# A change to a kernel

A Trainium2 kernel in raw Bass. Each change is traced through the code before it is run; then its result is given, and at the end why.

## The inputs

From the reference program:

~~~python
D_MODEL = 1024
BATCH = 1
SEQ = 256
DEPTH = 2
CHUNK = 64
Q_BLOCK = 128
ROPE_THETA = 500000.0
NORM_EPS = 1e-6
N_MIXERS = 2
DA_HEADS = 8
DA_HEAD_DIM = D_MODEL // (2 * DA_HEADS)
DA_ROT = DA_HEAD_DIM // 4
MLA_HEADS = 16
MLA_Q_RANK = 384
MLA_KV_RANK = 256
MLA_NOPE = 64
MLA_ROPE = 32
MLA_V = 64
FFN_HIDDEN = 2816
CONV_WIDTH = 3
N_DA_LAYERS = (DEPTH + N_MIXERS - 1) // N_MIXERS
N_MLA_LAYERS = DEPTH // N_MIXERS
N_CONV_LAYERS = (DEPTH + N_MIXERS - 1) // N_MIXERS
N_ATTN_LAYERS = DEPTH // N_MIXERS
N_HEADS = 16
N_KV_HEADS = 4
HEAD_DIM = D_MODEL // N_HEADS
GROUP = N_HEADS // N_KV_HEADS
WINDOW = 128
BLOCK = 128
NEG_INF = -1e30
N_BUCKETS = 32
MAX_DISTANCE = 128
PEER_HEADS = 8
N_KEYS = 128
N_EXPERTS = N_KEYS * N_KEYS
PEER_TOPK = 16
QUERY_DIM = 256
SUB_DIM = QUERY_DIM // 2
PEER_CHUNK = 128
RMS_EPS = 1e-6
_drawn_inputs = setup_inputs
def setup_inputs(seed=0):
    out = dict(first_inputs(seed))
    for name, value in second_inputs(seed + 1).items():
        if name != "x":
            out[name + "_2"] = value
    return out
def setup_inputs(seed=0):
    import zlib
    import numpy as np
    out = dict(_drawn_inputs(seed))
    spreads = {}
    factors = {'attn_norm_g': 2.85,
     'ffn_norm_g': 4.421,
     'da_subln_g': 4.836,
     'mla_q_norm_g': 8.0,
     'mla_kv_norm_g': 8.0,
     'ffn_conv_b': 4.578,
     'final_norm_g': 4.127,
     'attn_norm_g_2': 8.0,
     'attn_sink_2': 8.0,
     'rel_bias_2': 8.0,
     'ffn_norm_g_2': 8.0,
     'peer_w_q_2': 3.814,
     'peer_subkeys_2': 3.816,
     'peer_u_2': 4.225,
     'peer_v_2': 3.794,
     'final_norm_g_2': 2.879}
    for name, (base, spread) in spreads.items():
        noise = np.random.default_rng([zlib.crc32(name.encode()), seed]).standard_normal(out[name].shape)
        drawn = base * np.exp(spread * noise) if base else spread * noise
        out[name] = __import__('jax').numpy.asarray(drawn.astype(out[name].dtype))
    for name, factor in factors.items():
        out[name] = (out[name] * factor).astype(out[name].dtype)
    return out
~~~

## The kernel

This version passes the check below. Parts that the changes do not touch are left out, as marked.

~~~python
from contextlib import ExitStack
import numpy as np
import concourse.bass as bass
from concourse import mybir
ALU = mybir.AluOpType
ACT = mybir.ActivationFunctionType
AX = mybir.AxisListType
F32 = mybir.dt.float32
F32R = mybir.dt.float32r
U32 = mybir.dt.uint32
P = 128
T = 256
TT = T // P
# ... lines 14 to 28 left out
BLK = 1024
RING = 4
# ... lines 31 to 78 left out
HOTS = 4
# ... lines 80 to 85 left out
def program(nc, I, consts, hot, laid_columns, laid_rows, out):
# ... lines 87 to 114 left out
    landed, slot_sum = {}, [0] * RING
    for b in range(at[0]):
        slot_sum[b % RING] += 16
        landed[b] = slot_sum[b % RING]
# ... lines 119 to 127 left out
        B = plan[f"peer{layer}"][0]
        return B + i if i < LEAD else B + 2 * i - 1
    def v_block(layer, i):
        B = plan[f"peer{layer}"][0] + LEAD
# ... lines 132 to 134 left out
    with ExitStack() as ctx:
# ... lines 136 to 148 left out
        raw = sb("raw", [P, RING, BLK])
        hi_at = here[0]
        hi = sb("hi", [P, RING, BLK], F32R)
        lo_at = here[0]
        lo = sb("lo", [P, RING, BLK], F32R)
        xl_at = here[0] + KD * T * 4
        xx = sb("xx", [P, 2, KD, T], F32R)
        xh, xl = xx[:, 0], xx[:, 1]
# ... lines 157 to 159 left out
        early = sb("early", [P, RING, BLK], F32, offset=hi_at)
# ... lines 161 to 171 left out
        PS = ctx.enter_context(nc.psum_tensor("PS", [P, 8, 512], F32))
# ... lines 173 to 190 left out
        def lead_row(layer, j):
            if j < 16:
                s = (plan[f"peer{layer}"][0] + LEAD + j // 4) % RING
                return early[:, s, (j % 4) * T:(j % 4 + 1) * T]
# ... lines 195 to 200 left out
        def S(name):
            if name not in sems:
                sems[name] = ctx.enter_context(nc.semaphore(name))
            return sems[name]
        raw_in = [S(f"raw_in{i}") for i in range(RING)]
# ... lines 206 to 210 left out
        xt_hi, xt_lo = S("xt_hi"), S("xt_lo")
# ... lines 212 to 226 left out
        nmax = small[:, 64:96].rearrange("p (s t) -> p s t", t=TT)
        twice = small[:, 96:128].rearrange("p (s t) -> p s t", t=TT)
# ... lines 229 to 250 left out
        da.S, da.PT = view(12288, 16, 384), view(18432, 4, 384)
# ... lines 252 to 268 left out
        mla.S, mla.PT = view(17728, 16, 384), view(23872, 8, 384)
# ... lines 270 to 287 left out
        gqa.S, gqa.PT = view(7168, 16, 512), view(23552, 4, 512)
# ... lines 289 to 302 left out
        def new_pairs(a, s):
            last = a.need(min(s + 2, a.nsub - 1))
            return range(0 if s == 0 else a.need(min(s + 1, a.nsub - 1)) + 1, last + 1)
# ... lines 306 to 326 left out
        seltmp = [view(8192, TT * PH, TOPK, TOPK), view(4096, TT * PH, TOPK, TOPK)]
        rows_end = view(28416, 2, TT, PH, TOPK)
        G = view(0, P, T)
        cbuf = view(12288, 2, 4, T)
        sil = view(14336, 2, 2 * T)
        prod = view(15360, 2, 2 * T)
        cvC, cvU, cvZ = view(12288, KD, T), view(14336, KD, T), view(16384, KD, T)
        cvY = view(18432, 2, 4, T)
        xt = {}
        n = 0
        for name, kcs in (("n0", 8), ("oda", 8), ("n1", 8), ("n2", 8), ("mcq", 3), ("mck", 2), ("omla", 8), ("n3", 8),
                          ("n4", 8), ("n5", 8), ("n6", 8), ("ogqa", 8), ("n7", 8)):
            xt[name] = (n, kcs)
            n += kcs
        norms = {}
        for i, (name, adds, j) in enumerate((("n0", 0, 0), ("n1", 4, 0), ("n2", 8, 1), ("n3", 12, 1), ("f0", 16, 2), ("n4", 20, 2),
                                             ("n5", 24, 3), ("n6", 28, 4), ("n7", 32, 4), ("f1", 36, 5))):
            norms[name] = (i, adds, j)
        BEHIND = ("n0", "n2", "n6")
        xadds = {"da_wo": 0, "down0": 4, "mla_wo": 8, "down1": 12, "cout": 20, "peer0": 24, "gqa_wo": 28,
                 "peer1": 32}
        quarters = [(t, slice(h * 512, (h + 1) * 512)) for t in range(TT) for h in range(2)]
        tcopies = {"da_qkv": 0, "mla_in": 6, "mla_uq": 8, "mla_ukv": 11, "gqa_qkv": 15}
        aux_at, aux_bank = {}, {}
        N_PARAMS = 7
        def bias_heads(engine, n):
            for x in range(3):
                src = bass.AP(dtab.tensor, 4 * n * 512 + P * (2 - x), [[1, P], [512, 4], [1, P]])
                engine.dma_start(gbias[:, x, 4 * n:4 * n + 4, :], src).then_inc(S(f"bias_in{n}"), 16)
        block = ctx.enter_context(nc.Block())
        @block.tensor
        def _(pe):
            aux_free = []
            acc_free = {}
            bank_free = {}
            def aux(key, free, bank=None):
                n = len(aux_free)
                b = 4 + n % 4 if bank is None else bank
                for s, v in bank_free.get(b, []):
                    pe.wait_ge(s, v)
                bank_free[b] = free
                aux_free.append(free)
                aux_at[key], aux_bank[key] = n + 1, b
                return b
            def acc_ready(g):
                for s, v in acc_free.get(g - 2, []):
                    pe.wait_ge(s, v)
            fresh = [None]
            def input_ready(kc):
                if fresh[0] is not None:
                    pe.wait_ge(xt_lo, fresh[0] + kc + 1)
            def mm3(o, ah, al, bh, bl, start, stop):
                pe.matmul(o, ah, bh, start=start, stop=False)
                pe.matmul(o, ah, bl, start=False, stop=False)
                return pe.matmul(o, al, bh, start=False, stop=stop)
            def rows_group(B, G0, per, ncol, k0=0, ex=0, behind=None):
                pair = 2 * (G0 % 2)
                kc, last = k0, k0 + sum(per) - 1
                for b, m in enumerate(per):
                    pe.wait_ge(lo_made, made(B + b) + ex)
                    s = (B + b) % RING
                    for j in range(m):
                        input_ready(kc)
                        for t in range(TT):
                            w = slice(j * ncol, (j + 1) * ncol)
                            ts = slice(t * P, (t + 1) * P)
                            i = mm3(PS[:, pair + t, 0:ncol], xh[:, kc, ts], xl[:, kc, ts], hi[:, s, w],
                                    lo[:, s, w], kc == k0, kc == last)
                        kc += 1
                    i.then_inc(split_used, 1)
                    if behind:
                        behind(b)
                fresh[0] = None
            def cols_group(B, G0, ex=0):
                pair = 2 * (G0 % 2)
                for b in range(4):
                    pe.wait_ge(lo_made, made(B + b) + ex)
                    s = (B + b) % RING
                    for j in range(2):
                        kc = 2 * b + j
                        input_ready(kc)
                        for n in range(4):
                            w = slice(j * 512 + n * P, j * 512 + (n + 1) * P)
                            i = mm3(PS[:, pair + n // 2, (n % 2) * T:(n % 2 + 1) * T], hi[:, s, w], lo[:, s, w],
                                    xh[:, kc, :], xl[:, kc, :], kc == 0 and n % 2 == 0, kc == 7 and n % 2 == 1)
                    i.then_inc(split_used, 1)
                fresh[0] = None
            def paired_group(B, G0, ex=0):
                pair = 2 * (G0 % 2)
                for b in range(4):
                    pe.wait_ge(lo_made, made(B + b) + ex)
                    s = (B + b) % RING
                    for j in range(4):
                        kc = 4 * (b // 2) + j
                        input_ready(kc)
                        for n in range(2):
                            w = slice(j * T + n * P, j * T + (n + 1) * P)
                            i = mm3(PS[:, pair + b % 2, n * T:(n + 1) * T], hi[:, s, w], lo[:, s, w],
                                    xh[:, kc, :], xl[:, kc, :], kc == 0 and n == 0, kc == 7 and n == 1)
                    i.then_inc(split_used, 1)
                fresh[0] = None
            def wide(name, ah, al, kcs, within={}):
                B, G0 = plan[name]
                def part(kc, t, h):
                    ts = slice(t * P, (t + 1) * P)
                    w = slice(h * 512, (h + 1) * 512)
                    s = (B + kc) % RING
                    return mm3(PS[:, 2 * ((G0 + h) % 2) + t, :], ah[:, kc, ts], al[:, kc, ts], hi[:, s, w],
                               lo[:, s, w], kc == 0, kc == kcs - 1)
                early = RING if name in ("down0", "down1", "cout") else 0
                first = 0 if name == "cout" else 1
                if not early:
                    acc_ready(G0)
                acc_ready(G0 + first)
                for kc in range(early):
                    pe.wait_ge(lo_made, made(B + kc))
                    for t in range(TT):
                        part(kc, t, first)
                if early:
                    acc_ready(G0 + 1 - first)
                for kc in range(kcs - 2):
                    if kc in within:
                        within[kc]()
                    pe.wait_ge(lo_made, made(B + kc))
                    input_ready(kc)
                    for t in range(TT):
                        for h in (1 - first,) if kc < early else (0, 1):
                            i = part(kc, t, h)
                    i.then_inc(split_used, 1)
                if name in ("down0", "down1"):
                    pe.wait_ge(S("act_lo"), 11 * (int(name[-1]) + 1))
                for t in range(TT):
                    for h in range(2):
                        for kc in (kcs - 2, kcs - 1):
                            if t == 0 and h == 0:
                                pe.wait_ge(lo_made, made(B + kc))
                                input_ready(kc)
                            i = part(kc, t, h)
                            if t and h:
                                i.then_inc(split_used, 1)
                        if not (t and h):
                            i.then_inc(part_summed, 1)
                fresh[0] = None
                for h in range(2):
                    acc_free[G0 + h] = [(x_new, xadds[name] + 3 + h)]
            def turn(name, src, js=None, ready=None, bank=None):
                base, kcs = xt[name]
                for j in range((kcs + 1) // 2) if js is None else js:
                    ks = [k for k in (2 * j, 2 * j + 1) if k < kcs]
                    b = aux((name, j), [(xt_lo, base + ks[-1] + 1)], bank() if bank else None)
                    for s, v in ready(j) if ready else ():
                        pe.wait_ge(s, v)
                    for k in ks:
                        for t in range(TT):
                            c = ((k % 2) * 2 + t) * P
                            i = pe.transpose(PS[:, b, c:c + P], src(t, k), ident)
                    i.then_inc(aux_full, 1)
            def norm(name):
                base, kcs = xt[name]
                b = [aux((name, j), [(xt_lo, base + 2 * j + 2)]) for j in range(4)]
                adds = norms[name][1]
                src = X if name in BEHIND else XS
                for t in range(TT):
                    if name not in BEHIND:
                        pe.wait_ge(xs_made, 4 * norms[name][2] + 2 * t + 2)
                    elif adds:
                        pe.wait_ge(x_new, adds - 3 + 2 * t + 1)
                    else:
                        pe.wait_ge(S(f"x_in{t}"), 16)
                    for k in range(KD):
                        c = ((k % 2) * 2 + t) * P
                        i = pe.transpose(PS[:, b[k // 2], c:c + P], src[:, t, k * P:(k + 1) * P], ident)
                        if t and k % 2:
                            i.then_inc(aux_full, 1)
                fresh[0] = base
            def turn_heads(a, js, bank):
                ao = S(f"{a.name}_o_read")
                turn("o" + a.name, lambda t, k: a.O[:, t, k * P:(k + 1) * P], js,
                     lambda j: [(ao, (8 * j + 7) // 7 + 1)], bank)
            def attention(a, groups):
                nm = a.name
                aq, ak, am, aw, ap, av = (S(f"{nm}_{x}") for x in
                                          ("qT_made", "kT_made", "max_made", "w_made", "pT_made", "values_made"))
                rows = S(f"{nm}_rows_ready")
                count = [0]
# ... lines 512 to 514 left out
                def pair(j):
# ... lines 516 to 535 left out
                def turn_weights(s):
                    pe.wait_ge(aw, s + 1)
                    b = aux((nm, "p", s), [(ap, s + 1)], bank())
                    for n, (_, _, c) in enumerate(a.blocks):
                        i = pe.transpose(PS[:, b, n * P:(n + 1) * P], a.S[:, s, c:c + P], ident)
                    i.then_inc(aux_full, 1)
                def values(s):
# ... lines 543 to 546 left out
                    for t in range(TT):
                        ks = [(n, kt) for n, (qt, kt, _) in enumerate(a.blocks) if qt == t]
# ... lines 549 to 560 left out
                def pairs(s):
                    for j in new_pairs(a, s) if s < a.nsub else ():
                        pair(j)
# ... lines 564 to 584 left out
                def rest(first, paired=False):
                    for s in range(first, a.nsub + 7):
                        step(s, paired and s == first)
# ... lines 588 to 591 left out
            def peer(layer):
# ... lines 593 to 596 left out
                def hidden(i, ex=0, exa=0):
# ... lines 598 to 603 left out
                    s = n % RING
                    both = PS[:, 6 + i % 2, :].rearrange("p (c t) -> p c t", c=2)
                    for k in range(KD):
                        if i == LEAD and k % 2 == 0:
                            pe.wait_ge(S("x_low"), 4 * layer + k // 2 + 1)
                        pe.matmul(both, hi[:, s, k * P:(k + 1) * P], xx[:, :, k, :], start=k == 0, stop=False)
                    for k in range(KD):
                        m = pe.matmul(both[:, 0, :], lo[:, s, k * P:(k + 1) * P], xh[:, k, :], start=False, stop=k == KD - 1)
                    m.then_inc(split_used, 1)
                def values(i, ex=0, exa=0):
# ... lines 614 to 616 left out
                    s = n % RING
                    for t in range(TT):
                        for h in range(2):
                            ts = slice(t * P, (t + 1) * P)
                            w = slice(h * 512, (h + 1) * 512)
                            m = mm3(PS[:, 2 * ((G0 + h) % 2) + t, :], Ah[:, i % 2, ts], Al[:, i % 2, ts],
                                    hi[:, s, w], lo[:, s, w], i == 0, i == P - 1)
# ... lines 624 to 646 left out
            def routing(layer):
# ... lines 648 to 669 left out
                def lead(j):
                    n = u_block(layer, j)
                    s = n % RING
# ... lines 673 to 691 left out
                for m, (what, inc) in enumerate((((1, 0), 1), ((2,), 1))):
                    pe.wait_ge(S("sel_made"), 3 * layer + (2, 3)[m])
                    b = aux((wq, "sel", m), [(S("sel_turned"), 2 * layer + m + 1)])
                    for x, w in enumerate(what):
# ... lines 696 to 698 left out
                def batch(b, first=False):
                    bk = 4 + (n0 + b) % 4
                    if first:
# ... lines 702 to 712 left out
                for b in range(-1, 64):
                    if b >= 0:
                        batch(b, first=b < 4)
                    for n, at_b in enumerate(LEAD_AFTER):
# ... lines 717 to 721 left out
                aux_bank[(wq, "last")] = 4 + (n0 + 60) % 4
            tcopy = (S("copied_act"), S("copied_dve"))
            def rows_linear(name, groups, after=()):
                B, G0 = plan[name]
                for g, (per, ncol, k0) in enumerate(groups):
                    acc_ready(G0 + g)
                    rows_group(B, G0 + g, per, ncol, k0)
# ... lines 729 to 757 left out
            fresh[0] = xt["oda"][0]
            wide("da_wo", xh, xl, KD)
            def ffn(layer, nm):
# ... lines 761 to 766 left out
                base = 11 * layer
                g = 2
                with pe.Fori(0, 4, 1) as it:
                    for g in (2, 3):
                        pe.wait_ge(done, base + g - 1 + it * 2)
                        paired_group(B + 4 * g, G0 + g, it * 8)
                pe.wait_ge(done, base + 9)
                paired_group(B + 40, G0 + 10)
                for g in (9, 10):
                    acc_free[G0 + g] = [(done, base + g + 1)]
# ... lines 777 to 795 left out
            fresh[0] = xt["omla"][0]
            wide("mla_wo", xh, xl, KD, {2: lambda: turn_heads(mla, (3,), lambda: 4)})
# ... lines 798 to 806 left out
            for layer in range(2):
                if layer:
# ... lines 809 to 822 left out
                    fresh[0] = xt["ogqa"][0]
                    wide("gqa_wo", xh, xl, KD, {2: lambda: turn_heads(gqa, (3,), lambda: 4)})
# ... lines 825 to 828 left out
        def _(act):
            cp = nc.scalar
            def split(B, size=BLK, ex=0):
                s = B % RING
                act.wait_ge(raw_in[s], landed[B] + 4 * ex)
                if B >= RING:
                    act.wait_ge(split_used, B - RING + 1 + ex)
                cp.activation(hi[:, s, 0:size], raw[:, s, 0:size], ACT.Copy).then_inc(hi_made, 1)
# ... lines 837 to 841 left out
            def turned(name, gain, first=0, ks=None):
                base, kcs = xt[name]
                for k in range(kcs) if ks is None else ks:
# ... lines 845 to 848 left out
                    cp.activation(xh[:, first + k, :], PS[:, b, (k % 2) * T:(k % 2 + 1) * T], ACT.Copy,
                                  scale=sc).then_inc(xt_hi, 1)
            def norm(name, gain=None):
# ... lines 852 to 862 left out
                for q, (t, w) in enumerate(quarters):
# ... lines 864 to 882 left out
            def two_norms(gain):
# ... lines 884 to 891 left out
                for q, (t, w) in enumerate(quarters):
# ... lines 893 to 908 left out
            def attention(a):
                nm = a.name
                w_all = P * len(a.blocks)
                def soft(s):
                    act.wait_ge(S(f"{nm}_twice_made"), s + 1)
                    if s >= 5:
                        act.wait_ge(S(f"{nm}_w_made"), s - 4)
                    for t, c, w in a.segs:
                        cp.activation(a.hb[:, s % 5, c:c + w], a.S[:, s, c:c + w], ACT.Exp, scale=-2.0,
                                      bias=twice[:, s, t:t + 1]).then_inc(S(f"{nm}_guess_made"), 1)
                    act.wait_ge(S(f"{nm}_guess_made"), 2 * s + 2)
                    for t, c, w in a.segs:
                        cp.activation(a.S[:, s, c:c + w], a.S[:, s, c:c + w], ACT.Tanh, scale=-1.0,
                                      bias=nmax[:, s, t:t + 1]).then_inc(S(f"{nm}_tanh_made"), 1)
# ... lines 923 to 963 left out
                def rest(first):
                    for s in range(first, a.nsub + (11 if a is da else 6)):
# ... lines 966 to 1041 left out
            def ffn(layer, nm, gain):
                norm(nm, gain)
                B, G0 = plan[f"up{layer}"]
                base = 11 * layer
# ... lines 1046 to 1053 left out
                def silu(g, it=0):
                    act.wait_ge(S("conv_made"), 4 * (base + g) + 4 + it * 8)
                    cp.activation(sil[:, g % 2, :], cbuf[:, g % 2, 0:2, :].rearrange("p a b -> p (a b)"),
                                  ACT.Tanh, scale=0.5).then_inc(S("silu_made"), 1)
                def hi_out(g, it=0):
                    act.wait_ge(S("prod_made"), base + g + 1 + it * 2)
# ... lines 1060 to 1086 left out
            def rows_linear(name, groups, dst, after=(), normed=None):
                B, G0 = plan[name]
                ends = []
                for per, ncol, _ in groups:
# ... lines 1091 to 1144 left out
            for g in range(6):
# ... lines 1146 to 1156 left out
                else:
                    if g == 5:
                        splits_to(plan["cout"][0] + RING)
# ... lines 1160 to 1163 left out
            def routing(layer):
# ... lines 1165 to 1182 left out
                def lead(j):
# ... lines 1184 to 1186 left out
                    bk = j % 4 if j < LEAD - 1 else aux_bank[(wq, "last")]
# ... lines 1188 to 1205 left out
                for b in range(-1, 64):
                    if b >= 0:
                        batch(b)
                    for n, at_b in enumerate(LEAD_AFTER[:-2]):
# ... lines 1210 to 1212 left out
            def peer(layer, lead):
# ... lines 1214 to 1228 left out
                for p in range(RING):
# ... lines 1230 to 1233 left out
                with act.Fori(0, (LEAD - 2) // 4, 1) as it:
                    for p in range(4):
                        lead_high(p + 2, it * 4)
                        split(M + p + RING, BLK, it * 4)
                p0 = LEAD - 2
                with act.Fori(0, (P - LEAD - 2) // 2, 1) as it:
                    for x in range(2):
                        split(M + p0 + RING + 2 * x, BLK, it * 4)
                        gelu(LEAD + x, it * 2)
                        split(M + p0 + RING + 2 * x + 1, BLK, it * 4)
# ... lines 1244 to 1277 left out
            for n, (t, w) in enumerate(((0, slice(0, D)),) + tuple(quarters[2:])):
# ... lines 1279 to 1282 left out
        def _(dve):
            V = nc.vector
            chain = [0]
            step = S("dve_step")
            def link(ins):
                chain[0] += 1
                ins.then_inc(step, 1)
                dve.wait_ge(step, chain[0])
            def last(instructions):
                for ins in instructions:
                    chain[0] += 1
                    ins.then_inc(step, 1)
                dve.wait_ge(step, chain[0])
            def split(B, size=BLK, ex=0):
                s = B % RING
                dve.wait_ge(hi_made, made(B) + ex)
                V.tensor_tensor(lo[:, s, 0:size], raw[:, s, 0:size], hi[:, s, 0:size].bitcast(F32),
                                ALU.subtract).then_inc(lo_made, 1)
            def rsqrt(ms, root, out, tmp):
                link(V.reciprocal(out, root))
                link(V.scalar_tensor_tensor(tmp, out, -0.5, out, ALU.mult, ALU.mult))
                link(V.tensor_tensor(tmp, tmp, ms, ALU.mult))
                return V.scalar_tensor_tensor(out, tmp, 1.5, out, ALU.add, ALU.mult)
            def exp_small(x, n, ni, r, p):
                link(V.tensor_scalar(x, x, -87.0, 88.0, ALU.max, ALU.min))
                link(V.tensor_scalar(n, x, 1.0 / float(np.log(2.0)), 12582912.0, ALU.mult, ALU.add))
                link(V.tensor_scalar(n, n, 12582912.0, None, ALU.subtract))
                link(V.scalar_tensor_tensor(r, n, -0.693359375, x, ALU.mult, ALU.add))
                link(V.scalar_tensor_tensor(r, n, 2.12194440054690583e-4, r, ALU.mult, ALU.add))
                terms = [1.0]
                for k in range(1, 9):
                    terms.append(terms[-1] / k)
                link(V.tensor_scalar(p, r, terms[8], None, ALU.mult))
                for k in range(7, 0, -1):
                    link(V.scalar_tensor_tensor(p, p, terms[k], r, ALU.add, ALU.mult))
                link(V.tensor_scalar(p, p, 1.0, None, ALU.add))
                link(V.tensor_scalar(n, n, 127.0, None, ALU.add))
                link(V.tensor_copy(ni, n))
                link(V.tensor_scalar(ni, ni, 23, None, ALU.logical_shift_left))
                link(V.tensor_tensor(x, p, ni.bitcast(F32), ALU.mult))
            nxt = [0]
            def splits_to(B):
                while nxt[0] < B:
                    split(nxt[0], sizes.get(nxt[0], BLK))
                    nxt[0] += 1
            def turned(name, gain, first=0, ks=None):
                base, kcs = xt[name]
                for k in range(kcs) if ks is None else ks:
                    b = aux_bank[(name, k // 2)]
                    dve.wait_ge(xt_hi, base + min(k - k % 2 + 2, kcs))
                    src = PS[:, b, (k % 2) * T:(k % 2 + 1) * T]
                    xhk = xh[:, first + k, :].bitcast(F32)
                    if gain is None:
                        i = V.tensor_tensor(xl[:, first + k, :], src, xhk, ALU.subtract)
                    else:
                        g = pT[:, gain + k:gain + k + 1] if isinstance(gain, int) else gain
                        i = V.scalar_tensor_tensor(xl[:, first + k, :], src, g, xhk, ALU.mult, ALU.subtract)
                    i.then_inc(xt_lo, 1)
            def mean(name, t):
                i, adds, j = norms[name]
                dve.wait_ge(sq_made, 4 * i + 2 * t + 2)
                V.tensor_scalar(ss[:, 4 + t:5 + t], ss[:, 2 * t:2 * t + 1], ss[:, 2 * t + 1:2 * t + 2], EPS, ALU.add,
                                ALU.add).then_inc(ms_made, 1)
            def root(name, t):
                i, adds, j = norms[name]
                dve.wait_ge(rt_made, 2 * i + t + 1)
                rsqrt(ss[:, 4 + t:5 + t], ss[:, 6 + t:7 + t], rstd[:, t:t + 1], rstd[:, 2 + t:3 + t]).then_inc(S("rstd_made"), 1)
            def scaled(name, t):
                i, adds, j = norms[name]
                dve.wait_ge(S("rstd_made"), 2 * i + t + 1)
                if name == "f1":
                    dve.wait_ge(S("gain_in"), 32)
                    for w in ((slice(0, 512), slice(512, D)) if t else (slice(0, D),)):
                        V.scalar_tensor_tensor(XS[:, t, w], X[:, t, w], rstd[:, t:t + 1], fing[:, w], ALU.mult,
                                               ALU.mult).then_inc(S("final_made"), 1)
                else:
                    V.tensor_scalar(XS[:, t, 0:512], X[:, t, 0:512], rstd[:, t:t + 1], None, ALU.mult).then_inc(xs_made, 1)
            def add_x(name, B_end, then, gain):
                _, G0 = plan[name]
                if "peer" in name:
                    dve.wait_ge(S("x_back"), 16 * (int(name[-1]) + 1))
                for q, (t, w) in enumerate(quarters):
                    if q < 3:
                        dve.wait_ge(part_summed, 3 * list(xadds).index(name) + q + 1)
                    else:
                        mean(then, 0)
                        if "peer" not in name:
                            root(then, 0)
                        dve.wait_ge(split_used, B_end)
                    V.tensor_tensor(X[:, t, w], X[:, t, w], PS[:, 2 * ((G0 + q % 2) % 2) + t, :], ALU.add).then_inc(x_new, 1)
                if then in BEHIND:
                    turned(then, gain)
                    mean(then, 1)
                    if "peer" in name:
                        root(then, 0)
                    root(then, 1)
                    return
                if "peer" in name:
# ... lines 1381 to 1441 left out
            def rope(x1, x2, cos, sin, t1, t2, o1=None, o2=None):
                last([V.tensor_tensor(t1, x1, sin, ALU.mult), V.tensor_tensor(t2, x2, sin, ALU.mult)])
                o1, o2 = (x1 if o1 is None else o1), (x2 if o2 is None else o2)
                last([V.tensor_tensor(o1, x1, cos, ALU.mult), V.tensor_tensor(o2, x2, cos, ALU.mult)])
                last([V.tensor_tensor(o1, o1, t2, ALU.subtract), V.tensor_tensor(o2, o2, t1, ALU.add)])
            def clear_keys(a):
                v = vda if a is da else vback
                last([V.memset(a.kT[0][P // 2:P, :, :], 0.0), V.memset(a.kT[1][0:P // 2, :, :], 0.0),
                      V.memset(v[:, :, :, a.e:a.e + 1], 1.0)])
            def attention(a):
                nm = a.name
                cols = a.segs[-1][1] + a.segs[-1][2]
                def largest(s):
# ... lines 1455 to 1458 left out
                    for t, c, w in a.segs:
                        extra = gbias[:, 1 - t:3 - t, s, :] if a is gqa else mask[:, 2 * P - w:2 * P].unsqueeze(1)
                        k = w // P if a is gqa else 1
                        V.tensor_tensor_reduce(a.S[:, s, c:c + w].rearrange("p (k n) -> p k n", k=k),
                                               PS[:, b, c:c + w].rearrange("p (k n) -> p k n", k=k), extra, -1.0,
                                               neg_sinks[:, s:s + 1] if a is gqa else 3.0e38, ALU.add, ALU.min,
                                               nmax[:, s, t:t + 1]).then_inc(S(f"{nm}_max_made"), 1)
                def begin(s):
                    dve.wait_ge(S(f"{nm}_tanh_made"), 2 * s + 2)
                    dve.wait_ge(S(f"{nm}_comp_made"), s + 1)
# ... lines 1469 to 1474 left out
                def head_out(h):
# ... lines 1476 to 1480 left out
                    last([V.tensor_scalar(da.otmp[:, t, :], o[:, t, 0, 0:a.e], rden[:, 2 * h, t:t + 1], None, ALU.mult) for t in range(TT)])
# ... lines 1482 to 1507 left out
                def step(s, between=None):
# ... lines 1509 to 1525 left out
                    if a is gqa and s == a.nsub:
                        dve.wait_ge(S("gqa_max_made"), 2 * GQA_H)
                        V.tensor_tensor(sink_e.rearrange("p (s t) -> p s t", t=TT), nmax, sinks.unsqueeze(2).to_broadcast([P, GQA_H, TT]),
# ... lines 1529 to 1533 left out
                    for b, at_s in enumerate(PARTS_AT[nm]):
                        if at_s == s:
                            part_out(b)
                def rest(first):
                    for s in range(first, a.nsub + (8 if a is da else 4)):
                        step(s)
                    close()
                def close():
                    oview = a.O.rearrange("p t (h e) -> p t h e", e=a.e)
                    if a is da:
# ... lines 1544 to 1550 left out
                        for j in range(3):
                            hs = slice(2 * j, 2 * j + 2)
# ... lines 1553 to 1606 left out
            def rope_heads(half, t):
# ... lines 1608 to 1611 left out
                part = heads[:, t, :, 8 * half:8 * half + 8, :]
                t1, t2 = (da.tmp[:, c, t].rearrange("p (x g) d -> p x g d", x=2) for c in range(2))
                rope(part[:, :, :, 0:R], part[:, :, :, R:2 * R], cos, sin, t1, t2)
# ... lines 1615 to 1645 left out
            def ffn(layer):
                B, G0 = plan[f"up{layer}"]
                base = 11 * layer
                W = W_FFN + layer * 8 * FT
                def conv(g, back, it=0):
                    tap = 2 - back
                    done = S("conv_a") if back == 1 else S("conv_b")
                    if g < 10:
                        dve.wait_ge(done, 4 * (base + g) + 4 + it * 8)
                    for n in range(4):
                        if g == 10 and n % 2 == 0:
                            dve.wait_ge(done, 4 * (base + g) + n + 2)
# ... lines 1658 to 1662 left out
                def prod_out(g, it=0):
                    dve.wait_ge(S("conv_made"), 4 * (base + g) + 4 + it * 8)
                    dve.wait_ge(S("silu_made"), base + g + 1 + it * 2)
                    gate = cbuf[:, g % 2, 0:2, :].rearrange("p a b -> p (a b)")
                    V.scalar_tensor_tensor(sil[:, g % 2, :], sil[:, g % 2, :], 1.0, gate, ALU.add, ALU.mult).then_inc(S("gate_made"), 1)
                    dve.wait_ge(S("gate_made"), base + g + 1 + it * 2)
                    V.scalar_tensor_tensor(prod[:, g % 2, :], sil[:, g % 2, :], 0.5, cbuf[:, g % 2, 2:4, :].rearrange("p a b -> p (a b)"),
                                           ALU.mult, ALU.mult).then_inc(S("prod_made"), 1)
                def lo_out(g, it=0):
                    dve.wait_ge(S("act_hi"), base + g + 1 + it * 2)
# ... lines 1673 to 1675 left out
                def read(g, it=0):
                    dve.wait_ge(S("conv_made"), 4 * (base + g) + 4 + it * 8)
# ... lines 1678 to 1704 left out
            def rows_linear(name, groups, dst, after=(), normed=None):
                B, G0 = plan[name]
                ends = []
                for per, ncol, _ in groups:
# ... lines 1709 to 1725 left out
            def scaled_part(x, c0, c1):
                m = slice(2 * x, 2 * x + 2)
# ... lines 1728 to 1784 left out
            for g in range(6):
# ... lines 1786 to 1791 left out
                half = slice(4 * (g % 2), 4 * (g % 2) + 4)
                if g in (2, 3):
# ... lines 1794 to 1801 left out
                    last([V.scalar_tensor_tensor(cvZ[:, k, 1:T], cvU[:, k, 0:T - 1], pT[:, W_CONV2 + k:W_CONV2 + k + 1],
                                                 cvZ[:, k, 1:T], ALU.mult, ALU.add) for k in ks])
                    last([V.scalar_tensor_tensor(cvZ[:, k, 0:T - 1], cvU[:, k, 1:T], pT[:, W_CONV2 + 2 * KD + k:W_CONV2 + 2 * KD + k + 1],
                                                 cvZ[:, k, 0:T - 1], ALU.mult, ALU.add) for k in ks])
                if g >= 4:
                    if g == 5:
                        splits_to(plan["cout"][0] + RING - 1)
# ... lines 1809 to 1813 left out
                    if g == 5:
                        splits_to(plan["cout"][0] + RING)
# ... lines 1816 to 1818 left out
            def routing(layer):
                wq = f"wq{layer}"
                B, G0 = plan[wq]
                def top16(src, src2, vals, idx):
                    last([V.max(v[:, 0:8], s) for s, v in zip(src, vals)])
# ... lines 1824 to 1827 left out
                    last(ins)
                    last([V.max(v[:, 8:16], s2) for s2, v in zip(src2, vals)])
                    last([V.max_index(x[:, 8:16], v[:, 8:16], s2) for s2, v, x in zip(src2, vals, idx)])
# ... lines 1831 to 1847 left out
                last([V.tensor_copy(sif, siu)])
                for t in range(TT):
                    halves = sv[:, t].rearrange("p (h c) k -> p h c k", c=2)
                    n = WHOLE * TOPK
                    for lo_a, hi_a, nb, c0 in ((0, WHOLE, TOPK, 0), (WHOLE, TOPK, CUT, n)):
# ... lines 1853 to 1856 left out
                        last([ins])
# ... lines 1858 to 1866 left out
                last([V.tensor_copy(tpf, tpu)])
                for r, step_p, first in ((ra, TOPK, 0), (rb, CUT, WHOLE * TOPK - WHOLE * CUT)):
                    link(V.tensor_scalar(r, tpf, 1.0 / step_p, -first / step_p - (step_p - 1) / (2.0 * step_p), ALU.mult, ALU.add))
# ... lines 1870 to 1877 left out
                for c in range(2):
# ... lines 1879 to 1881 left out
                    last([V.scalar_tensor_tensor(seltmp[c][:, :, :, m], rows, float(m), keys[:, :, m:m + 1].to_broadcast([P, TT * PH, TOPK]),
# ... lines 1883 to 1893 left out
                last([V.tensor_reduce(wsum, tv, AX.X, ALU.add)])
                last([V.reciprocal(wsum, wsum)])
# ... lines 1896 to 1907 left out
                def batch(b, ex=0):
                    if b >= HOTS:
                        dve.wait_ge(aux_full, n0 + b - HOTS + 1 + ex)
                    first = oh[:, b % HOTS, 1, :].rearrange("p (t i) -> p t i", t=4)
                    chosen = selT[:, 1, bass.ds(4 * b + 4 * ex, 4)].unsqueeze(2).to_broadcast([P, 4, P])
                    V.tensor_tensor(first, iota4, chosen, ALU.is_equal).then_inc(hot, 1)
# ... lines 1914 to 1922 left out
            def peer(layer):
# ... lines 1924 to 1929 left out
                def x_low(n):
                    w = slice(2 * n, 2 * n + 2)
                    V.tensor_tensor(xl[:, w, :], xw[:, w, :], xh[:, w, :].bitcast(F32),
# ... lines 1933 to 1958 left out
                        split(M + p0 + 2 * x + 1, BLK, it * 4)
                add_parts(P - 2)
                split(B + 2 * P - 1)
                add_parts(P - 1)
                nxt[0] = B + 2 * P
                if layer == 0:
                    splits_to(B + 2 * P + 2)
                add_x(f"peer{layer}", B + 2 * P, *(("f1", None) if layer else ("n6", G_ATTN2)))
            routing(0)
            peer(0)
            clear_keys(gqa)
            B, G0 = plan["gqa_qkv"]
            copies = tcopies["gqa_qkv"]
            rows = S("gqa_rows_ready")
            def group_copy(g):
                dve.wait_ge(split_used, B + 4 * g + 4)
                dve.wait_ge(S("rstd_made"), 2 * norms["n6"][0] + 2)
                V.tensor_scalar(gqkv[:, 1, qkv_cols[g]:qkv_cols[g] + 512], PS[:, 2 * ((G0 + g) % 2) + 1, :], rstd[:, 1:2], None,
                                ALU.mult).then_inc(S("copied_dve"), 1)
            def both_copied(g):
                dve.wait_ge(S("copied_act"), copies + g + 1)
                dve.wait_ge(S("copied_dve"), copies + g + 1)
            one, rest = attention(gqa)
            splits_to(B + 8)
            group_copy(0)
            both_copied(0)
            last([V.tensor_copy(kdup[:, t], gqkv[:, t, D:D + GQA_KV * GQA_DH].rearrange("p (g d) -> p g d", d=GQA_DH)
                                .unsqueeze(2).to_broadcast([P, GQA_KV, 2, GQA_DH])) for t in range(TT)])
            V.tensor_copy(small[:, 5:6], neg_lam).then_inc(rows, 1)
            splits_to(B + 12)
            group_copy(1)
            both_copied(1)
            V.tensor_copy(small[:, 5:6], neg_lam).then_inc(rows, 1)
            for s in range(3):
                one(s)
            group_copy(2)
            both_copied(2)
            V.tensor_copy(small[:, 5:6], neg_lam).then_inc(rows, 1)
            rest(3)
            wide("gqa_wo", 8, "n7", G_FFN2 + KD)
            routing(1)
            peer(1)
        @block.gpsimd
        def _(pool):
            def attention(a):
                cols = a.segs[-1][1] + a.segs[-1][2]
                def double(s):
                    pool.wait_ge(S(f"{a.name}_max_made"), 2 * s + 2)
                    nc.gpsimd.tensor_scalar(twice[:, s, :], nmax[:, s, :], 2.0, None, ALU.mult).then_inc(S(f"{a.name}_twice_made"), 1)
                def plus_one(s):
                    pool.wait_ge(S(f"{a.name}_guess_made"), 2 * s + 2)
                    h = a.hb[:, s % 5, 0:cols]
                    nc.gpsimd.tensor_scalar(h, h, 1.0, None, ALU.add).then_inc(S(f"{a.name}_comp_made"), 1)
                double(0)
                for s in range(a.nsub):
                    if s + 1 < a.nsub:
                        double(s + 1)
                    plus_one(s)
            attention(da)
            attention(mla)
            for layer in range(2):
                if layer:
                    attention(gqa)
                a0 = layer * P
                pool.wait_ge(split_used, plan[f"wq{layer}"][0] + 16)
                for n in range(4):
                    w = slice(2 * n, 2 * n + 2)
                    nc.gpsimd.tensor_tensor(xw[:, w, :], xl[:, w, :].bitcast(F32), xh[:, w, :].bitcast(F32),
                                            ALU.add).then_inc(S("x_whole"), 1)
                pool.wait_ge(S("places_made"), layer + 1)
                st = seltmp[1]
                for m in range(DVE_KEYS, TOPK):
                    nc.gpsimd.tensor_scalar(st[:, :, :, m], tijf[:, 1].rearrange("p t h k -> p (t h) k"), float(m), None,
                                            ALU.is_equal).then_inc(S("keys_compared"), 1)
                pool.wait_ge(S("keys_compared"), (TOPK - DVE_KEYS) * (layer + 1))
                keys = sif.rearrange("p t (h c) k -> p (t h) c k", c=2)[:, :, 1, DVE_KEYS:]
                nc.gpsimd.tensor_tensor(st[:, :, :, DVE_KEYS:], st[:, :, :, DVE_KEYS:],
                                        keys.unsqueeze(2).to_broadcast([P, TT * PH, TOPK, TOPK - DVE_KEYS]),
                                        ALU.mult).then_inc(S("keys_picked"), 1)
                def lead_low(i, ex=0):
                    pool.wait_ge(S("lead_high"), LEAD * layer + i + 1 + ex)
                    if i >= 2:
                        pool.wait_ge(split_used, v_block(layer, i - 2) + 1 + ex)
                    g = G[:, bass.ds(i + ex, 1), :].rearrange("p a b -> p (a b)")
                    nc.gpsimd.tensor_tensor(Al[:, i % 2, :], g, Ah[:, i % 2, :].bitcast(F32), ALU.subtract).then_inc(S("a_made"), 1)
                def weigh(i, ex=0):
                    pool.wait_ge(S("gelu_made"), (P - LEAD) * layer + i - LEAD + 1 + ex)
                    pool.wait_ge(split_used, v_block(layer, i - 2) + 1 + 2 * ex)
                    s = i % 2
                    g = G[:, bass.ds(i + ex, 1), :].rearrange("p a b -> p (a b)")
                    nc.gpsimd.tensor_tensor(Af[:, s, :], gl[:, s, :], g, ALU.mult).then_inc(S("a_raw"), 1)
                    nc.gpsimd.tensor_tensor(Ah[:, s, :], gl[:, s, :], g, ALU.mult).then_inc(S("a_raw"), 1)
                    pool.wait_ge(S("a_raw"), 2 * ((P - LEAD) * layer + i - LEAD) + 2 + 2 * ex)
                    nc.gpsimd.tensor_tensor(Al[:, s, :], Af[:, s, :], Ah[:, s, :].bitcast(F32), ALU.subtract).then_inc(S("a_made"), 1)
                lead_low(0)
                lead_low(1)
                with pool.Fori(0, (LEAD - 2) // 2, 1) as it:
                    for i in (2, 3):
                        lead_low(i, it * 2)
                weigh(LEAD)
                with pool.Fori(0, (P - LEAD - 2) // 2, 1) as it:
# ... lines 2060 to 2063 left out
        def _(sp):
# ... lines 2065 to 2080 left out
            def block_in(B, src, ex=0, shape=None):
                s = B % RING
                if B >= RING:
                    if B - RING in leads:
                        sp.wait_ge(split_used, B - RING + 1)
                    else:
                        sp.wait_ge(lo_made, made(B - RING) + ex)
# ... lines 2088 to 2098 left out
            def wide(name, w, kcs):
                B = plan[name][0]
                for k in range(kcs):
                    block_in(B + k, w[k * P:(k + 1) * P, :])
            def ffn(layer):
# ... lines 2104 to 2106 left out
                def group(it):
                    for b in range(4):
                        s = (B + b) % RING
                        sp.wait_ge(lo_made, made(B + b - RING) + it * 4)
# ... lines 2111 to 2117 left out
            def even(name, w, groups, cols=None):
                B = plan[name][0]
                w = tiles(w)
                for g in range(groups):
                    c = 512 * (g if cols is None else cols[g])
                    for b in range(4):
                        if B + 4 * g + b == RING:
# ... lines 2125 to 2201 left out
    arrays, I = {}, {}
# ... lines 2203 to 2212 left out
        I[name] = nc.dram_tensor("in_" + name, a.shape, mybir.dt.from_np(a.dtype), kind="ExternalInput").ap()
# ... lines 2214 to 2229 left out
~~~

## The check

Each version is built for the chip and then run in the instruction-level simulator with its race detector on. The run must end, and the outputs must be finite and agree with the reference within bounds. A version can fail by a data race, a semaphore race, a deadlock, NaN or inf, wrong values, a read of memory that it has not written, or a refusal by the build. The simulator fills memory that was never written with NaN and refuses most reads of bytes that still belong to an earlier tile. The race detector takes semaphore waits and drains, with what follows from them, as order. Queue order serves between TensorE's matmuls and transposes, except in the row-tile case below; on another engine it does not order a compute instruction's write after an earlier compute instruction's read, whatever the distance. It also counts as data races, when nothing orders them, two engines on one PSUM bank and 32-partition quadrant, reads included; two matmuls from different row tiles of one tiling mode into one bank and quadrant; and two Pool instructions in which different Q7 cores both read or both write the same 16 partitions, the cores being counted from each operand's start partition. A wait on an engine's compute instruction covers its earlier compute instructions. Most reads of SBUF or PSUM bytes last written under another tensor's name are refused, padding included.

## Change 1, to the kernel above

~~~diff
--- before.py
+++ after.py
@@ -372,9 +372,21 @@
                 for s, v in acc_free.get(g - 2, []):
                     pe.wait_ge(s, v)
             fresh = [None]
-            def input_ready(kc):
+            def high_ready(kc):
+                if fresh[0] is not None:
+                    pe.wait_ge(xt_hi, fresh[0] + kc + 1)
+            def low_ready(kc):
                 if fresh[0] is not None:
                     pe.wait_ge(xt_lo, fresh[0] + kc + 1)
+            def turned_products(kc, places, start, stop):
+                high_ready(kc)
+                for n, (o, xhk, xlk, wh, wl, x_moves) in enumerate(places):
+                    for w in (wh, wl):
+                        pe.matmul(o, w if x_moves else xhk, xhk if x_moves else w, start=start(n) and w is wh, stop=False)
+                low_ready(kc)
+                for n, (o, xhk, xlk, wh, wl, x_moves) in enumerate(places):
+                    i = pe.matmul(o, wh if x_moves else xlk, xlk if x_moves else wh, start=False, stop=stop(n))
+                return i
             def mm3(o, ah, al, bh, bl, start, stop):
                 pe.matmul(o, ah, bh, start=start, stop=False)
                 pe.matmul(o, ah, bl, start=False, stop=False)
@@ -386,12 +398,10 @@
                     pe.wait_ge(lo_made, made(B + b) + ex)
                     s = (B + b) % RING
                     for j in range(m):
-                        input_ready(kc)
-                        for t in range(TT):
-                            w = slice(j * ncol, (j + 1) * ncol)
-                            ts = slice(t * P, (t + 1) * P)
-                            i = mm3(PS[:, pair + t, 0:ncol], xh[:, kc, ts], xl[:, kc, ts], hi[:, s, w],
-                                    lo[:, s, w], kc == k0, kc == last)
+                        w = slice(j * ncol, (j + 1) * ncol)
+                        i = turned_products(kc, [(PS[:, pair + t, 0:ncol], xh[:, kc, t * P:(t + 1) * P], xl[:, kc, t * P:(t + 1) * P],
+                                                  hi[:, s, w], lo[:, s, w], False) for t in range(TT)],
+                                            lambda n: kc == k0, lambda n: kc == last)
                         kc += 1
                     i.then_inc(split_used, 1)
                     if behind:
@@ -404,11 +414,10 @@
                     s = (B + b) % RING
                     for j in range(2):
                         kc = 2 * b + j
-                        input_ready(kc)
-                        for n in range(4):
-                            w = slice(j * 512 + n * P, j * 512 + (n + 1) * P)
-                            i = mm3(PS[:, pair + n // 2, (n % 2) * T:(n % 2 + 1) * T], hi[:, s, w], lo[:, s, w],
-                                    xh[:, kc, :], xl[:, kc, :], kc == 0 and n % 2 == 0, kc == 7 and n % 2 == 1)
+                        ws = [slice(j * 512 + n * P, j * 512 + (n + 1) * P) for n in range(4)]
+                        i = turned_products(kc, [(PS[:, pair + n // 2, (n % 2) * T:(n % 2 + 1) * T], xh[:, kc, :], xl[:, kc, :],
+                                                  hi[:, s, w], lo[:, s, w], True) for n, w in enumerate(ws)],
+                                            lambda n: kc == 0 and n % 2 == 0, lambda n: kc == 7 and n % 2 == 1)
                     i.then_inc(split_used, 1)
                 fresh[0] = None
             def paired_group(B, G0, ex=0):
@@ -418,11 +427,10 @@
                     s = (B + b) % RING
                     for j in range(4):
                         kc = 4 * (b // 2) + j
-                        input_ready(kc)
-                        for n in range(2):
-                            w = slice(j * T + n * P, j * T + (n + 1) * P)
-                            i = mm3(PS[:, pair + b % 2, n * T:(n + 1) * T], hi[:, s, w], lo[:, s, w],
-                                    xh[:, kc, :], xl[:, kc, :], kc == 0 and n == 0, kc == 7 and n == 1)
+                        ws = [slice(j * T + n * P, j * T + (n + 1) * P) for n in range(2)]
+                        i = turned_products(kc, [(PS[:, pair + b % 2, n * T:(n + 1) * T], xh[:, kc, :], xl[:, kc, :],
+                                                  hi[:, s, w], lo[:, s, w], True) for n, w in enumerate(ws)],
+                                            lambda n: kc == 0 and n == 0, lambda n: kc == 7 and n == 1)
                     i.then_inc(split_used, 1)
                 fresh[0] = None
             def wide(name, ah, al, kcs, within={}):
@@ -448,10 +456,16 @@
                     if kc in within:
                         within[kc]()
                     pe.wait_ge(lo_made, made(B + kc))
-                    input_ready(kc)
-                    for t in range(TT):
-                        for h in (1 - first,) if kc < early else (0, 1):
-                            i = part(kc, t, h)
+                    if fresh[0] is None:
+                        for t in range(TT):
+                            for h in (1 - first,) if kc < early else (0, 1):
+                                i = part(kc, t, h)
+                    else:
+                        s = (B + kc) % RING
+                        i = turned_products(kc, [(PS[:, 2 * ((G0 + h) % 2) + t, :], ah[:, kc, t * P:(t + 1) * P],
+                                                  al[:, kc, t * P:(t + 1) * P], hi[:, s, h * 512:(h + 1) * 512],
+                                                  lo[:, s, h * 512:(h + 1) * 512], False) for t in range(TT) for h in range(2)],
+                                            lambda n: kc == 0, lambda n: False)
                     i.then_inc(split_used, 1)
                 if name in ("down0", "down1"):
                     pe.wait_ge(S("act_lo"), 11 * (int(name[-1]) + 1))
@@ -460,7 +474,7 @@
                         for kc in (kcs - 2, kcs - 1):
                             if t == 0 and h == 0:
                                 pe.wait_ge(lo_made, made(B + kc))
-                                input_ready(kc)
+                                low_ready(kc)
                             i = part(kc, t, h)
                             if t and h:
                                 i.then_inc(split_used, 1)
@@ -1329,7 +1343,7 @@
                 base, kcs = xt[name]
                 for k in range(kcs) if ks is None else ks:
                     b = aux_bank[(name, k // 2)]
-                    dve.wait_ge(xt_hi, base + min(k - k % 2 + 2, kcs))
+                    dve.wait_ge(xt_hi, base + k + 1)
                     src = PS[:, b, (k % 2) * T:(k % 2 + 1) * T]
                     xhk = xh[:, first + k, :].bitcast(F32)
                     if gain is None:
~~~

### Trace

1. The hunks in order.
 - `input_ready` becomes `high_ready` (PE waits on `xt_hi`) and `low_ready` (PE waits on `xt_lo`). `turned_products` is new: all xh products of a chunk, then all xl products.
 - `rows_group`, `cols_group` and `paired_group` call it for banks 0–3 with `hi`/`lo` slot `s`.
 - The `wide` main loop uses it only when `fresh[0]` is set, and its tail uses `low_ready`.
 - DVE `turned`: the wait on `xt_hi` drops from `base + min(k - k % 2 + 2, kcs)` to `base + k + 1`. It guards a read of the aux bank and of `xh`, and a write of `xl`.

2. Operand algebra of `turned_products`. In `rows_group`, `mm3(o, xh, xl, hi, lo)` gave xh·hi, xh·lo, xl·hi. With `x_moves` False the new code issues `(o, xhk, wh)`, `(o, xhk, wl)` and later `(o, xlk, wh)`: the same three. In `cols_group`, `mm3(o, hi, lo, xh, xl)` gave hi·xh, hi·xl, lo·xh. With `x_moves` True the code issues wh·xh, wl·xh and wh·xl: the same three. Shapes and SBUF operands are as before, so they remain legal.

3. Does the reordering spoil the start flags? `start(n) and w is wh` is true only on the first matmul of a place, because `wh` and `wl` are separate access patterns.
 In `cols_group` at kc = 0, n = 0 starts bank `pair` and adds lo. n = 1 has no start, finds the bits of columns 256–511 clear and overwrites, then adds. n = 2 starts bank `pair+1`, and n = 3 follows likewise. The xl products then add to all four. The Trainium skill's page on PSUM states that `first_mm` clears the bits of the whole bank, and that a later write without it overwrites where they are clear. No second start hits a bank within the group.
 In `paired_group`, b = 0 starts bank `pair` at kc = 0, n = 0, and b = 1 starts `pair+1`. b = 2 and b = 3 have kc 4–7 and no start. In `rows_group` each t has its own bank. At the last trips `stop` falls on the final xl product. The sums are right.

4. Does PE read anything unwritten? For kc = 0 of "oda", base = 8, so `high_ready` waits for `xt_hi` 9, which the ACT write of `xh[:, 0]` meets. `low_ready` waits for `xt_lo` 9, met by the DVE write of `xl[:, 0]`. For kc = 5 both wait for 14; for kc = 7, 16. `lo_made` still precedes the reads of `hi` and `lo`. `split_used` is still incremented on the last matmul, an xl product. This closes for the printed groups.

5. Does `wide` lose the early halving? The old loop took `(1 - first,) if kc < early`, while the new branch always takes both h. `early` is nonzero only for down0, down1 and cout. The printed `fresh[0] =` assignments before `wide` belong to da_wo, mla_wo and gqa_wo, where `early` is 0. `paired_group` ends with `fresh[0] = None`, which covers the printed FFN path into down. The code directly before cout is not printed, so nothing is concluded about it. For da_wo, trips kc = 0..5 start at kc = 0, and the tail kc 6 and 7 waits on `xt_lo` 15 and 16. Each of those follows the DVE wait for the same chunk's `xt_hi`, so xh is covered too. The `within` call at kc = 2 transposes into bank 4, away from banks 0–3.

6. Now the DVE wait. In ACT `turned`, for ascending k, the printed line is `cp.activation(xh[:, first + k, :], PS[:, b, (k % 2) * T:(k % 2 + 1) * T], ...).then_inc(xt_hi, 1)`. DVE reads `src = PS[:, b, (k % 2) * T:(k % 2 + 1) * T]` with `b = aux_bank[(name, k // 2)]`. Chunks 0 and 1 therefore share one bank: chunk 0 in columns 0–255, chunk 1 in columns 256–511.

7. First trip of a printed call: `add_x` for mla_wo runs `turned(then, gain)` with n2, if n2 is its `then`. From `xt`, n0 is 0, oda 8, n1 16 and n2 24. The old wait for k = 0 was `xt_hi` 26, after ACT had read both halves. The new wait is 25. It is met when ACT finishes k = 0, while ACT's next read, k = 1, is of the same bank and the same 128 partitions. For k = 1 the wait is 26, so that pair is closed. For k = 2 it is 27, against ACT's k = 3 read in the next bank; for k = 6 it is 31, against ACT's k = 7. Up to four open pairs arise per eight-chunk turn, whichever base applies.

8. Could something else order ACT's odd read after DVE's even read, or the reverse? Lines 845–848, before the activation, are left out. They are unchanged, however, and before the change DVE's k = 0 waited for ACT's k = 1 increment. If ACT's k = 1 had waited for DVE's k = 0, the passing version would have deadlocked. So no such wait is there. In the other direction, the removed wait was the edge: value 25 covers ACT's k = 0 only, and `xt_hi` is raised one per chunk. The PE edge does not help, since `aux_full` is incremented once both chunks are transposed, freeing both reads together.

9. Do disjoint columns excuse it? The PSUM page of the Trainium skill says that two engines on one bank and quadrant collide even for a ScalarE read beside a VectorE read at different columns. The check counts reads too. The pair is therefore a conflict, with both accesses ready once ACT's k = 0 completes.

10. Remaining places. Is aux-bank reuse still safe? `aux` frees a bank at `(xt_lo, base + ks[-1] + 1)`. DVE's last chunk of the bank waits for ACT's last, so both readers are done, including mcq's odd last chunk (kcs = 3, k = 2, wait base + 3). `xh` read by PE while DVE reads it is read against read in SBUF, which closes. No wait cycle is added: PE waits for ACT and DVE, and the new DVE threshold only asks for less.

11. Weighing. The PE side computes the same sums with sufficient waits. The DVE wait gives up the order between ACT's read of the odd half and DVE's read of the even half of one bank. That pair is unordered at k = 0 of a turn, so the forecast is a data race of the PSUM bank kind, met at the first turned input. Wrong values or a hang would need something not found.

Verdict before the run: it fails with a data race (chance of passing: 4 in 100).

### Result

The version failed with a data race.

~~~text
PsumBankConflict: PSUM bank conflict (core 0): DVE READ(PS) and the earlier Activation READ(PS) both use PSUM bank 4, partitions 0-31, and nothing orders them: the earlier instruction is Activation instruction #3 and engine DVE is only synchronized with Activation instructions through #2.
Prior Instruction I-8101 : ACT Activation out=[dt.float32r@xx_54_set+256:[[4096, 128], [1, 256]]] in=[dt.float32@PS_set+2304:[[4096, 128], [1, 256]], 0, dt.float32@pT_60_set+1:[[445, 128], [1, 1]], 0] func=ActivationFunctionType.Copy  update:S[xt_hi]++1
Current Instruction I-10858 : DVE TensorScalarPtr wait:S[xt_hi]>=1 out=[dt.float32r@xx_54_set+2048:[[4096, 128], [1, 256]]] in=[dt.float32@PS_set+2048:[[4096, 128], [1, 256]], dt.float32@pT_60_set:[[445, 128], [1, 1]], dt.float32@xx_54_set:[[4096, 128], [1, 256]]] op0=AluOpType.mult reverse0=False op1=AluOpType.subtract reverse1=False apply_transpose=False is_tensor_scalar_addr=False is_scalar_tensor_tensor=True is_tensor_tensor_scan=False negate_second_output=False  update:S[xt_lo]++1
~~~

## Trying a fix

Steps 6 to 9 found this fault. Activation instruction #3 is the read of the odd half at PS+2304 (k = 1), and DVE, released by `xt_hi` >= 1, reads the even half at PS+2048 in bank 4. A repair can put both Activation reads before DVE's first one, as the old wait did.

~~~diff
--- before.py
+++ after.py
@@ -1344,5 +1344,5 @@
                 for k in range(kcs) if ks is None else ks:
                     b = aux_bank[(name, k // 2)]
-                    dve.wait_ge(xt_hi, base + k + 1)
+                    dve.wait_ge(xt_hi, base + min(k - k % 2 + 2, kcs))
                     src = PS[:, b, (k % 2) * T:(k % 2 + 1) * T]
                     xhk = xh[:, first + k, :].bitcast(F32)
~~~

DVE again reads a bank only after ACT has read both of its chunks, and the matrix engine keeps its split waits, high products first. The new risk is there: a high product now runs on `xt_hi` alone, and a left-out caller may have `xh` written elsewhere, or reach `wide` for cout with `fresh` set, where kc below `early` would repeat one half. The PSUM pair of a group is freed as before. No cycle is visible. Chance of passing: 77 in 100.

The patched version passed the check.

The run confirms that the patch cures the fault: both Activation reads of a bank again precede DVE's first. The reordered PE products, tested here together with the old DVE wait, also pass the check; the patched version was not run on a chip. Given up is one line of the change, and with it the overlap of DVE's even chunk with Activation's odd one. The forecast's risk about left-out callers was a guess.

## Why change 1 failed

The deciding rule stands in the check and on the Trainium skill's PSUM page: two engines may not access one bank × quadrant at once, a ScalarE read beside a VectorE read at disjoint columns included. Before the change `base + min(k - k % 2 + 2, kcs)` protected these lines, because it gave both chunks of a bank the same threshold. The page measured `PSUM_COLLISION` and wrong data for such reads, so on a chip the failing version could raise that error and return wrong values whenever the reads overlap.

The trace in hindsight. The forecast before the change's run was right, by the true cause. Steps 6 and 7 decided it, with step 9 supplying the rule.

Step 4 is false in "for kc = 7, 16" as far as it covers both waits: for "oda", `wide` calls `turned_products` only for kc 0–5, and the tail calls `low_ready` alone, so only `xt_lo` is awaited at 16. Step 5 has it right.

Step 7 worked its numbers on n2 (25 against 26), with `then` guessed, and the guess is wrong: `norms` gives n2 `adds` 8, which `down0` reaches (`xadds` 4), while `mla_wo` (`xadds` 8) leads to n3 (`adds` 12), which is not in `BEHIND`. The message shows "n0", 1 against 2, the same arithmetic. Step 8 inferred from the passing version what lines 845–848 cannot contain, and the message confirms that nothing orders the pair.

Step 5 left cout open. The patched version passed with that branch in place, so no fault showed there. The run bears out steps 2, 3 and 10 on the sums and on the reuse of the banks.

To carry over. When a wait is loosened from a pair of chunks to one chunk, check whether the chunks share a PSUM bank and a 32-partition quadrant: if nothing orders another engine's read of the other half, the two accesses can collide, even read against read at disjoint columns.
